# A change to a kernel

A Trainium2 kernel in raw Bass. Each change is traced through the code before it is run; then its result is given, and at the end why.

## The inputs

From the reference program:

~~~python
D_MODEL = 1024
BATCH = 1
SEQ = 256
DEPTH = 1
HEAD_DIM = 64
NSA_HEADS = 8
NSA_KV_GROUPS = 2
NSA_HPG = NSA_HEADS // NSA_KV_GROUPS
NSA_WIDTH = NSA_HEADS * HEAD_DIM
NSA_KV_COLS = NSA_KV_GROUPS * HEAD_DIM
FOX_HEADS = 8
FOX_WIDTH = FOX_HEADS * HEAD_DIM
CMP_BLOCK = 32
CMP_STRIDE = 16
CMP_HIDDEN = 256
SEL_BLOCK = 64
SEL_TOPN = 16
SEL_Q_BLOCK = 32
WINDOW = 512
Q_BLOCK = 128
N_EXPERTS = 32
TOP_K = 4
D_FF = D_MODEL
SWIGLU_LIMIT = 7.0
SWIGLU_ALPHA = 1.702
RMS_EPS = 1e-6
NEG_INF = -1e30
FORCED_SCORE = 1e9
S1 = NSA_WIDTH
S2 = S1 + 6 * NSA_KV_COLS
S3 = S2 + 3 * NSA_HEADS
S4 = S3 + 3 * FOX_WIDTH
S5 = S4 + FOX_HEADS
D_IN = S5 + 2 * D_MODEL
kernel_name = 'hybrid_nsa_fox_moe_block'
~~~

The reference program's inputs, by name, type and shape:

~~~text
x: float32 [1, 256, 1024]
g_attn: float32 [1, 1024]
w_in: float32 [1, 1024, 4896]
qn_nsa: float32 [1, 64]
kn_cmp: float32 [1, 64]
kn_sel: float32 [1, 64]
kn_win: float32 [1, 64]
pos_cmp_k: float32 [1, 32, 64]
w_ck1: float32 [1, 2048, 256]
b_ck1: float32 [1, 256]
w_ck2: float32 [1, 256, 64]
b_ck2: float32 [1, 64]
pos_cmp_v: float32 [1, 32, 64]
w_cv1: float32 [1, 2048, 256]
b_cv1: float32 [1, 256]
w_cv2: float32 [1, 256, 64]
b_cv2: float32 [1, 64]
b_nsa_gate: float32 [1, 24]
qn_fox: float32 [1, 64]
kn_fox: float32 [1, 64]
b_forget: float32 [1, 8]
w_up_nsa: float32 [1, 512, 1024]
w_up_fox: float32 [1, 512, 1024]
b_merge: float32 [1, 2048]
w_out: float32 [1, 1024, 1024]
g_mlp: float32 [1, 1024]
w_router: float32 [1, 1024, 32]
b_router: float32 [1, 32]
w_e_gate: float32 [1, 32, 1024, 1024]
b_e_gate: float32 [1, 32, 1024]
w_e_up: float32 [1, 32, 1024, 1024]
b_e_up: float32 [1, 32, 1024]
w_e_down: float32 [1, 32, 1024, 1024]
b_e_down: float32 [1, 32, 1024]
~~~

## The kernel

This version passes the check below. Parts that the changes do not touch are left out, as marked.

~~~python
from contextlib import ExitStack
import concourse.bass as bass
from concourse import mybir
ALU = mybir.AluOpType
ACT = mybir.ActivationFunctionType
F32 = mybir.dt.float32
F32R = mybir.dt.float32r
I32 = mybir.dt.int32
AX = mybir.AxisListType
P = 128
T = 256
NT = T // P
D = 1024
KD = D // P
# ... lines 15 to 19 left out
NC = 16
CMP_BLOCK, CMP_STRIDE = 32, 16
E = 32
C = 64
ROUNDS = T // C
TOPK = 4
# ... lines 26 to 32 left out
IN_HEADS = EX_SLOTS
STEPS = 4
# ... lines 35 to 41 left out
def build(nc, a, out):
    with ExitStack() as ctx:
        def sb(name, shape, dt=F32):
            return ctx.enter_context(nc.sbuf_tensor(name, shape, dt))
        def sem(name):
            return ctx.enter_context(nc.semaphore(name))
        banks = [ctx.enter_context(nc.psum_tensor(f"bank{i}", [P, 512], F32)) for i in range(4)]
        bank45 = ctx.enter_context(nc.psum_tensor("bank45", [P, 2, 512], F32))
        bank67 = ctx.enter_context(nc.psum_tensor("bank67", [P, 2, 512], F32))
        PJ = [banks[0], banks[1]]
        S = [banks[2], banks[3]]
        TB = [bank45[:, 0, :], bank45[:, 1, :]]
        OB = [bank67[:, 0, :], bank67[:, 1, :]]
        LAST_BANKS = [[OB, [banks[1], banks[2]]], [TB, [banks[3], banks[0]]]]
        LAST_DOWN = [banks[3], banks[0]]
        PROJ = [bank67[:, 0, :], bank67[:, 1, :], banks[2], banks[3]] + [banks[0], banks[1]] * 4
        LIFT = [banks[0], banks[1], banks[2], banks[3], bank67[:, 0, :], bank67[:, 1, :], banks[0], banks[1]]
        FIRST_LEAD = banks[2]
        LAST_TURN = [TB[0], banks[2]]
        with ExitStack() as parts:
            w_hi, w_lo = (parts.enter_context(nc.sbuf_tensor(n, [P, KD, 512], F32R)) for n in ("w_hi", "w_lo"))
            hT_hi, hT_lo = (parts.enter_context(nc.sbuf_tensor(n, [P, KD, T], F32R)) for n in ("hT_hi", "hT_lo"))
        ring = sb("ring", [P, EX_SLOTS, 4096])
        spare = sb("spare", [P, 2, 4096])
        x = sb("x", [P, NT, D])
        with ExitStack() as parts:
            oT_hi = parts.enter_context(nc.sbuf_tensor("oT_hi", [P, 4, 2, T], F32R))
        xn = sb("xn", [P, NT, D])
# ... lines 70 to 72 left out
        with ExitStack() as parts:
            parts.enter_context(nc.sbuf_tensor("expert_rows", [P, 1536], F32))
            bias_parts = parts.enter_context(nc.sbuf_tensor("bias_parts", [P, 2, 512], F32R))
        OT_PLACE = (0, 3, 1, 2)
        heads = sb("heads", [P, 7200])
        hT = heads[:, 4096:6144].rearrange("p (k t) -> p k t", t=T)
        e_bias = heads[:, 2048:3072].rearrange("p (m n) -> p m n", m=2)
        late = ring[:, 6, :]
        work = sb("work", [P, 2304])
# ... lines 82 to 85 left out
        w_r = sb("w_r", [P, KD, E])
        ident = sb("ident", [P, P])
        causal = sb("causal", [P, T])
        upto = sb("upto", [P, P])
        before = upto
        ones = sb("ones", [P, P])
# ... lines 92 to 94 left out
        slot_no = sb("slot_no", [P, C])
# ... lines 96 to 98 left out
        in_tile = sb("in_tile", [P, NT * E])
        round_off = sb("round_off", [P, ROUNDS])
        total_i = sb("total_i", [1, 3], I32)
        e_sel = sb("e_sel", [P, 2, 2 * C], F32R)
        sel_cols = sb("sel_cols", [P, 2, E])
        less_hi = sb("less_hi", [P, 1])
        gain_m = sb("gain_m", [P, KD])
# ... lines 106 to 131 left out
        ex_lead = [hflat_x[:, 512 * i:512 * i + 512].rearrange("p (k s) -> p k s", s=2 * C) for i in range(2)]
        ex_tail = hflat_x[:, 1024:1536].rearrange("p (k s) -> p k s", s=2 * C)
# ... lines 134 to 151 left out
        gate = sm_(48, "p (t n) -> p t n", t=NT)
# ... lines 153 to 158 left out
        above = sm_(64, "p (t e) -> p t e", t=NT)
        tot = sm_(8)
        b_router = sm_(E)
# ... lines 162 to 175 left out
        equal = work[:, 256:320].rearrange("p (t e) -> p t e", t=NT)
        count = work[:, 320:384].rearrange("p (t e) -> p t e", t=NT)
        chosen = work[:, 384:448].rearrange("p (t e) -> p t e", t=NT)
        comb = work[:, 448:512].rearrange("p (t e) -> p t e", t=NT)
        hot = work[:, 1536:1792].rearrange("p (t u s) -> p t u s", t=NT, u=2)
# ... lines 181 to 183 left out
        logits = work[:, 1472:1536].rearrange("p (t e) -> p t e", t=NT)
        x_in = [sem(f"x_in{t}") for t in range(NT)]
        vec_in, small_in, ebias_in, bdown_in, out_sent = map(sem, (
            "vec_in", "small_in", "ebias_in", "bdown_in", "out_sent"))
        gain_rows_in, kv_lead_in, w_c2_in, w_r_in = map(sem, ("gain_rows_in", "kv_lead_in", "w_c2_in", "w_r_in"))
        gain_turned, gain_kept = sem("gain_turned"), sem("gain_kept")
        ring_in = [sem(f"ring_in{i}") for i in range(EX_SLOTS)] + [sem("in_heads")]
        spare_in = [sem(f"spare_in{i}") for i in range(2)]
        vrow_set, pool_step, consts_made = map(sem, ("vrow_set", "pool_step", "consts_made"))
        mean_made, inv_made = sem("mean_made"), sem("inv_made")
        order_made = sem("order_made")
        v_step, a_step, v_loop_step = sem("vector_step"), sem("scalar_step"), sem("vector_loop_step")
        vec_turned, vec_kept = sem("vec_turned"), sem("vec_kept")
        xn_made, xn_turned, hT_made = sem("xn_made"), sem("xn_turned"), sem("hT_made")
        hT_hi_made, hT_lo_made = sem("hT_hi_made"), sem("hT_lo_made")
        hi_made, chunk_used = sem("hi_made"), sem("chunk_used")
        lo_made, lo_made_v = sem("low_made_by_gpsimd"), sem("low_made_by_vector")
        proj_done, proj_read_a, proj_read_v = sem("proj_done"), sem("proj_read_a"), sem("proj_read_v")
        gates_kept, gates_tanh, f_abs, f_exp, f_ln, f_neg = map(sem, (
            "gates_kept", "gates_tanh", "f_abs", "f_exp", "f_ln", "f_neg"))
        f_summed, f_placed = sem("f_summed"), sem("f_placed")
        kv_turned, blk_made, hid_done, hid_in, hid_tanh, hid_made, hid_rows, hid_turned = map(sem, (
            "kv_turned", "blk_made", "hid_done", "hid_in", "hid_tanh", "hid_made", "hid_rows", "hid_turned"))
        ck_done, ck_kept, ck_turned, ck_ready = map(sem, ("ck_done", "ck_kept", "ck_turned", "ck_ready"))
        turned, kept_a, kept_v = sem("turned"), sem("kept_a"), sem("kept_v")
        cs_done, cs_max, cs_exp, cp_made, cp_turned, cpT_made = map(sem, (
            "cs_done", "cs_max", "cs_exp", "cp_made", "cp_turned", "cpT_made"))
        s_done, s_max, p_made, p_scaled, p_turned, pT_made, o_done = map(sem, (
            "s_done", "s_max", "p_made", "p_scaled", "p_turned", "pT_made", "o_done"))
        merge_done, merge_made = sem("merge_done"), sem("merge_made")
        oT_hi_made, oT_lo_made, up_done, y_made, yT_hi_made, yT_lo_made, out_used, out_done = map(sem, (
            "oT_hi_made", "oT_lo_made", "up_done", "y_made", "yT_hi_made", "yT_lo_made", "out_used",
            "out_done"))
        squared, xn_ready, summed, lg_moved, lg_exp, comb_made = map(sem, ("squared", "xn_ready", "summed", "lg_moved", "lg_exp", "comb_made"))
        lg_done, sel_made, pos_done, route_made, comb_turned, combT_made = map(sem, (
            "lg_done", "sel_made", "pos_done", "route_made", "comb_turned", "combT_made"))
# ... lines 220 to 225 stand in the diff
        g_made, sig_made, up_read, eh_made, eh_turned, ehT_made = map(sem, (
            "g_made", "sig_made", "up_read", "eh_made", "eh_turned", "ehT_made"))
        y_kept, spread_done, added, rows_added = map(sem, (
            "y_kept", "spread_done", "added", "rows_added"))
        last_in = {m: sem(f"last_quarter_of_{m}_in") for m in ("up", "down")}
        last_down, last_spread, last_added = sem("last_down_half"), sem("last_spread"), sem("last_added")
        def gain_of(r):
            return vcol[:, r:r + 1]
        WIDE = [([q_tok[:, t, i] for t in range(NT)], qT[:, i, :], scaled[:, 16 + i:17 + i]) for i in range(4)] \
            + [([k[:, t] for t in range(NT)], kT, gain_of(row)) for k, kT, row in ((ks_tok, ksT, R_KS), (kw_tok, kwT, R_KW))]
        N_WIDE = len(WIDE)
        UNITS = [(fk_tok, fkT, 2 * i, gain_of(R_KF)) for i in range(4)] \
# ... lines 238 to 241 left out
        INVERTED = [rr[:, 0:1], rr[:, 1:2]] + [rrq[:, 0:G]] * 4 + [rrq] * 5 + [ck_r[0:NC, :], rrq] \
            + [rr[:, 0:1], rr[:, 1:2]]
# ... lines 244 to 268 left out
        for name, pieces, k, n in BLOCKS:
            s = slot_of[name]
            place = heads if s == IN_HEADS else ring[:, s, :]
# ... lines 272 to 276 left out
        MERGE, UP, OUT, N_PIECES = N_SPLIT, N_SPLIT + 16, N_SPLIT + 16 + KD, N_SPLIT + 16 + 2 * KD
# ... lines 278 to 297 left out
        def split_piece(j):
# ... lines 299 to 310 left out
            kk = j - OUT
# ... lines 312 to 323 left out
        def ex_place(m, h, u, first=False):
# ... lines 325 to 333 left out
        def col(ap, n):
            return ap.unsqueeze(2).to_broadcast([ap.shape[0], ap.shape[1], n])
        @block.sync
        def _(sp):
# ... lines 338 to 352 left out
            for r0, name in ((R_QN, "qn_nsa"), (R_KC, "kn_cmp"), (R_KS, "kn_sel"), (R_KW, "kn_win"),
                             (R_QF, "qn_fox"), (R_KF, "kn_fox")):
                n = G if r0 in (R_QN, R_KC, R_KS, R_KW) else 1
                sp.dma_start(vrow[r0:r0 + 1, 0:n * DH].rearrange("r (u d) -> r u d", u=n),
                             a[name].unsqueeze(1).to_broadcast([1, n, DH])).then_inc(vec_in, 16)
# ... lines 358 to 361 left out
            def load_late():
                sp.dma_start(w_c2[:, 0, :, :], a["w_ck2"][0].rearrange("(c p) n -> p c n", p=P)).then_inc(w_c2_in, 16)
                sp.dma_start(w_c2[:, 1, :, :], a["w_cv2"][0].rearrange("(c p) n -> p c n", p=P)).then_inc(w_c2_in, 16)
                sp.dma_start(w_r[:, :, :], a["w_router"][0].rearrange("(k p) n -> p k n", p=P)).then_inc(w_r_in, 16)
                sp.dma_start(gain_m[:, :].rearrange("p (h k) -> p h k", h=2),
                             a["g_mlp"][0].rearrange("(h p k) -> p h k", h=2, p=P)).then_inc(gain_in, 16)
# ... lines 368 to 378 left out
            def load_spares():
                for h in range(2):
                    sp.dma_start(spare[:, h, :], source("gate", h, E - STEPS)).then_inc(spare_in[h], 16)
# ... lines 382 to 387 left out
            def expert_body(base, u, last=False, ends=False):
# ... lines 389 to 397 left out
                for i, (m, h, back) in enumerate(BODY):
                    if last and m == "gate":
                        continue
                    place = ex_place(m, h, u - back)
                    first = isinstance(it, int) and it == 1
# ... lines 403 to 405 left out
                    elif first and (m, h) == ("up", 0):
                        sp.wait_ge(half_done["gate"], 1)
# ... lines 408 to 450 left out
            sp.wait_ge(half_done["gate"], total)
            load_quarters("down", E - 1, ex_place("down", 1, STEPS - 1))
            xo = x[:, :, :].rearrange("p t (h c n) -> p t h c n", h=2, c=2)
            for c in range(2):
                for t in range(NT):
                    sp.wait_ge(last_added, 2 * NT * c + 2 * t + 2)
                    dst = out[0, P * t:P * t + P, :].rearrange("p (h c n) -> p h c n", h=2, c=2)
                    sp.dma_start(dst[:, :, c, :], xo[:, t, :, c, :]).then_inc(out_sent, 16)
            sp.wait_ge(out_sent, 64)
        @block.gpsimd
        def _(pool):
            n = [0]
            def step(ins):
                n[0] += 1
                ins.then_inc(pool_step, 1)
                pool.wait_ge(pool_step, n[0])
# ... lines 467 to 494 left out
            def invert():
# ... lines 496 to 498 left out
                nc.gpsimd.tensor_tensor(r, r, minus_half[0:r.shape[0], 0:r.shape[1]], ALU.pow).then_inc(inv_made, 1)
# ... lines 500 to 529 left out
        def _(act):
            n = [0]
            def step(ins):
                n[0] += 1
                ins.then_inc(a_step, 1)
                act.wait_ge(a_step, n[0])
# ... lines 536 to 547 left out
            def keep_high_tile(t, j):
                act.wait_ge(hT_made, 2 * t + j + 1)
                k, q = slice(4 * j, 4 * j + 4), slice(P * t, P * t + P)
                nc.scalar.activation(hT_hi[:, k, q], hT[:, k, q], ACT.Copy).then_inc(hT_hi_made, 1)
# ... lines 552 to 567 left out
            def keep_unit_a(n):
                act.wait_ge(turned, n + 1)
                if n < N_WIDE:
                    _, dst, gain = WIDE[n]
                    ins = nc.scalar.activation(dst, TB[0][:, 0:T], ACT.Copy, scale=gain)
                else:
                    _, dst, h0, gain = UNITS[n - N_WIDE]
# ... lines 575 to 585 left out
            for i in range(12):
# ... lines 587 to 607 left out
                elif b == 1:
# ... lines 609 to 611 left out
                    if t == 1:
                        act.wait_ge(gates_kept, 2)
                        nc.scalar.activation(gate[:, :, :], gates[:, :, 0:24], ACT.Tanh, scale=0.5).then_inc(gates_tanh, 1)
# ... lines 615 to 667 left out
            for kk in range(4, KD):
                act.wait_ge(out_used, kk - 3)
# ... lines 670 to 676 left out
            for t in range(NT):
                act.wait_ge(inv_made, N_INV - NT + t + 1)
# ... lines 679 to 684 left out
            def keep_hot(done):
                act.wait_ge(hotw_turned, done)
                nc.scalar.activation(hotT, bank45[:, 1, 0:T].rearrange("p (t q) -> p t q", t=NT), ACT.Copy).then_inc(hotT_made, 1)
            def keep_y(done):
                act.wait_ge(mat_done["down"], done)
                nc.scalar.activation(e_y, banks[3][:, :], ACT.Copy).then_inc(y_kept, 1)
# ... lines 691 to 709 left out
        def _(dve):
            n = [0]
            def step(ins):
                n[0] += 1
                ins.then_inc(v_step, 1)
                dve.wait_ge(v_step, n[0])
            n_inv = [0]
            def row_mean(t):
                dve.wait_ge(squared, t + 1)
                nc.vector.tensor_scalar(rr[:, t:t + 1], ss[:, t:t + 1], 1.0 / D, EPS, ALU.mult, ALU.add).then_inc(mean_made, 1)
            def norm_row_tile(t):
                n_inv[0] += 1
                dve.wait_ge(inv_made, n_inv[0])
                nc.vector.tensor_scalar(xn[:, t, :], x[:, t, :], rr[:, t:t + 1], None, ALU.mult).then_inc(xn_made, 1)
            def keep_hT_tile(gain_col, bank_list, base, t, js=(0, 1)):
                for j in js:
                    dve.wait_ge(xn_turned, base + 2 * t + j + 1)
                    nc.vector.tensor_tensor(hT[:, 4 * j:4 * j + 4, P * t:P * t + P],
                                            bank_list[2 * t + j][:, :].rearrange("p (k q) -> p k q", k=4),
                                            col(vcol[:, gain_col + 4 * j:gain_col + 4 * j + 4], P), ALU.mult).then_inc(hT_made, 1)
# ... lines 730 to 733 left out
            nc.vector.tensor_copy(vcol[:, R_GA:R_GA + KD], TB[0][:, 0:KD]).then_inc(gain_kept, 1)
            dve.wait_ge(gain_kept, 1)
            keep_hT_tile(R_GA, [PJ[0], PJ[1], S[0], S[1]], 0, 0)
            def keep_low_tile(t, js=(0, 1)):
                q = slice(P * t, P * t + P)
                for j in js:
# ... lines 740 to 742 left out
                    nc.vector.tensor_tensor(hT_lo[:, ks, q], hT[:, ks, q], hT_hi[:, ks, q], ALU.subtract).then_inc(hT_lo_made, 1)
# ... lines 744 to 757 left out
            def head_mean(i, n_heads):
# ... lines 759 to 761 left out
                nc.vector.tensor_scalar(rrq[:, 0:n_heads], ssq[:, 0:n_heads], 1.0 / DH, EPS, ALU.mult, ALU.add).then_inc(mean_made, 1)
                n_inv[0] += 1
            def head_scale(i, c0, n_heads, dst):
                dve.wait_ge(inv_made, n_inv[0])
                nc.vector.tensor_tensor(dst, PROJ[i][:, c0:c0 + n_heads * DH].rearrange("p (h d) -> p h d", d=DH),
                                        col(rrq[:, 0:n_heads], DH), ALU.mult).then_inc(proj_read_v, 1)
# ... lines 768 to 777 left out
            def make_blocks(v):
                dve.wait_ge(kv_turned, v + 1)
                tb = TB[v].rearrange("p (g t) -> p g t", g=G)
                for par in range(2):
                    lo = 64 * par
                    for half in range(2):
# ... lines 784 to 787 left out
                        dst = blk[v][lo:lo + 64, 8 * half:8 * half + 8, :, 0:NC - 1].rearrange("p m g i -> p g i m")
# ... lines 789 to 804 left out
            def scale_q(t):
                dve.wait_ge(inv_made, n_inv[0])
# ... lines 807 to 817 left out
            nc.vector.tensor_copy(hid_a, S[0][:, 0:P]).then_inc(hid_rows, 1)
# ... lines 819 to 835 left out
            def keep_unit(n):
                dve.wait_ge(turned, n + 1)
                if n < N_WIDE:
                    _, dst, gain = WIDE[n]
                    ins = nc.vector.tensor_scalar(dst, TB[1][:, 0:T], gain, None, ALU.mult)
                else:
                    _, dst, h0, gain = UNITS[n - N_WIDE]
# ... lines 843 to 849 left out
            nc.vector.scalar_tensor_tensor(out=hflat, in0=hid_b, scalar=1.0, in1=hid_a, op0=ALU.add, op1=ALU.mult).then_inc(hid_made, 1)
            head_scale(7, 0, HF, fk_tok[:, 1, :, 0:DH])
            dve.wait_ge(f_summed, 1)
            nc.vector.tensor_tensor(before[:, :], upto[:, :], ident[:, :], ALU.subtract).then_inc(order_made, 1)
            nc.vector.tensor_copy(b_router, OB[0][:, 32:64])
            nc.vector.tensor_copy(fk_tok[:, :, :, DH], OB[0][:, 0:16].rearrange("p (t h) -> p t h", t=NT)).then_inc(f_placed, 1)
# ... lines 856 to 864 left out
            nc.vector.tensor_scalar(ck_r[0:NC, :], ck_ss[0:NC, :], 1.0 / DH, EPS, ALU.mult, ALU.add).then_inc(mean_made, 1)
# ... lines 866 to 868 left out
            dve.wait_ge(inv_made, n_inv[0] - 1)
            nc.vector.tensor_tensor(ck64.rearrange("p (g d) -> p g d", g=G), S[1][0:NC, 0:P].rearrange("p (g d) -> p g d", g=G),
                                    col(ck_r[0:NC, :], DH), ALU.mult)
            nc.vector.tensor_copy(vc16, S[1][0:NC, P:2 * P]).then_inc(ck_kept, 1)
# ... lines 873 to 894 left out
            nc.vector.tensor_tensor(c3, c3, col(csum, NC), ALU.subtract).then_inc(cs_max, 1)
# ... lines 896 to 905 left out
            nc.vector.tensor_tensor(c3, c3, col(csum, NC), ALU.mult).then_inc(cp_made, 1)
            keep_unit(9)
            dve.wait_ge(cp_turned, 1)
            nc.vector.tensor_copy(cpT, S[1][:, 0:T].rearrange("p (t q) -> p t q", t=NT)).then_inc(cpT_made, 1)
            keep_unit(11)
            keep_unit(13)
            def row_max(i, u):
# ... lines 913 to 919 left out
                nc.vector.tensor_tensor_reduce(sm[u][:, P:384], S[u][:, P:384], mask[:, :], scale, -NEG * 2,
                                               ALU.add, ALU.min, nmx[:, u, 1:2]).then_inc(s_max, 1)
            def keep_pT(m):
                dve.wait_ge(p_turned, m + 1)
                nc.vector.tensor_copy(prT[m % 2], TB[m % 2][:, 0:384]).then_inc(pT_made, 1)
# ... lines 925 to 962 left out
            for c in range(KD):
# ... lines 964 to 966 left out
                step(nc.vector.scalar_tensor_tensor(out=nsa, in0=mergeT[:, c, :], scalar=1.0, in1=nsa, op0=ALU.add, op1=ALU.mult))
                nc.vector.tensor_tensor(nsa, tmp_up, nsa, ALU.add).then_inc(y_made, 1)
# ... lines 969 to 973 left out
            step(nc.vector.tensor_reduce(sel_cols[:, :, :], ident[:, :].rearrange("p (h q e) -> p h e q", h=2, q=2), AX.X, ALU.add))
            step(nc.vector.tensor_reduce(less_hi[:, :], ident[:, :].rearrange("p (h q e) -> p h q e", h=2, q=2)[:, :, 1, :],
                                         AX.XY, ALU.add))
            step(nc.vector.tensor_scalar(less_hi[:, :], less_hi[:, :], -1.0, None, ALU.mult))
            for e in range(2):
                last = nc.vector.tensor_copy(e_sel[:, e, :].rearrange("p (h s) -> p h s", h=2),
                                             sel_cols[:, :, e:e + 1].to_broadcast([P, 2, C]))
                last.then_inc(sel_ready, 1)
# ... lines 982 to 984 left out
            for m in range(2):
                nc.vector.scalar_tensor_tensor(out=bias_parts[:, m, :], in0=bias_hi[:, m, :], scalar=less_hi[:, 0:1],
                                               in1=e_bias[:, m, :], op0=ALU.mult, op1=ALU.add).then_inc(bias_made, 1)
                dve.wait_ge(bias_made, m + 1)
            keep_low(dve, nc.vector, OUT + 6, lo_made_v)
            keep_low(dve, nc.vector, OUT + 7, lo_made_v)
            def add_out(t, h):
                return nc.vector.scalar_tensor_tensor(out=x[:, t, 512 * h:512 * h + 512], in0=(S, TB)[t][h][:, :], scalar=0.5,
                                                      in1=x[:, t, 512 * h:512 * h + 512], op0=ALU.mult, op1=ALU.add)
            def mean_of(t):
                nc.vector.tensor_scalar(rr[:, t:t + 1], ss[:, t:t + 1], 1.0 / D, EPS, ALU.mult, ALU.add).then_inc(mean_made, 1)
                n_inv[0] += 1
            dve.wait_ge(out_done, 1)
            add_out(0, 0)
            add_out(0, 1).then_inc(summed, 1)
            dve.wait_ge(last_half, 1)
            add_out(1, 0).then_inc(summed, 1)
            out_banks = [PJ[0], PJ[1], OB[0], OB[1]]
# ... lines 1003 to 1046 stand in the diff
            for t in range(NT):
                last = nc.vector.tensor_tensor(rt[:, :, :, t], above[:, t, :].unsqueeze(1).to_broadcast([P, ROUNDS, E]),
                                               col(round_off[:, :], E), ALU.add)
# ... lines 1050 to 1055 stand in the diff
            for r in range(2, ROUNDS):
                step(nc.vector.scalar_tensor_tensor(out=tot[:, 1:2], in0=tot[:, 0:1], scalar=float(C * r), in1=tot[:, 1:2],
                                                    op0=ALU.is_gt, op1=ALU.add))
            step(nc.vector.tensor_scalar(tot[:, 2:3], tot[:, 1:2], float(E), float(E), ALU.mult, ALU.add))
            nc.vector.tensor_scalar(tot[:, 3:4], tot[:, 2:3], -1.0, None, ALU.add)
            step(nc.vector.tensor_scalar(tot[:, 4:5], tot[:, 2:3], -float(E), None, ALU.add))
            nc.vector.tensor_copy(total_i[:, :], tot[0:1, 2:5]).then_inc(route_made, 1)
            def expert(it, u, first, ends=False):
                k = [0]
                def chain(ins):
                    k[0] += 1
                    ins.then_inc(v_loop_step, 1)
                    dve.wait_ge(v_loop_step, it * CHAIN + k[0])
                rv = route[:, :].rearrange("p (s j) -> p s j", j=4)
                rcols = rv[:, it:it + 4, :] if isinstance(it, int) else rv[:, bass.ds(it, 4), :]
# ... lines 1071 to 1077 stand in the diff
                        for i in range(2):
                            j = 4 * (2 + i) + t
                            last = nc.vector.tensor_scalar(hot[:, t, i, :], slot_no[:, :], now[:, j:j + 1], None, ALU.is_equal)
                        last.then_inc(hot_made, 1)
                if not first:
                    dve.wait_ge(hotw_turned, it)
                for t in range(NT):
                    last = nc.vector.tensor_scalar(hotw[:, t, :, :], slot_no[:, :].unsqueeze(1).to_broadcast([P, 2, C]),
                                                   now[:, t:t + 1], now[:, 2 + t:3 + t], ALU.is_equal, ALU.mult)
                last.then_inc(hotw_made, 1)
                if not first and not ends:
                    next_sel(it, u)
                dve.wait_ge(mat_done["gate"], it + 1)
                nc.vector.tensor_scalar(e_g, banks[1][:, :], LIMIT, None, ALU.min).then_inc(g_made, 1)
                if not first:
                    add_rows(it - 1, 2 if ends else 4)
                dve.wait_ge(mat_done["up"], it + 1)
                if ends:
                    dve.wait_ge(sig_made, it + 1)
                    for i in range(2):
                        rows_u, rows_g, rows_s, up = (w.rearrange("q (p k) -> q p k", k=4)[:, :, 2 * i:2 * i + 2]
                                                      for w in (e_u, e_g, e_sig, banks[2][:, :]))
                        step(nc.vector.tensor_scalar(rows_u, up, LIMIT, -LIMIT, ALU.min, ALU.max))
                        step(nc.vector.scalar_tensor_tensor(out=rows_u, in0=rows_u, scalar=1.0, in1=rows_g, op0=ALU.add, op1=ALU.mult))
# ... lines 1102 to 1104 left out
                nc.vector.tensor_scalar(e_u, banks[2][:, :], LIMIT, -LIMIT, ALU.min, ALU.max).then_inc(up_read, 1)
                dve.wait_ge(up_read, it + 1)
                dve.wait_ge(g_made, it + 1)
                chain(nc.vector.scalar_tensor_tensor(out=e_u, in0=e_u, scalar=1.0, in1=e_g, op0=ALU.add, op1=ALU.mult))
# ... lines 1109 to 1112 left out
            def keep_hT(done):
                dve.wait_ge(eh_turned, done)
                nc.vector.tensor_copy(e_hT, bank45[:, 0, :].rearrange("p (k h s) -> p k h s", h=2, s=C)).then_inc(ehT_made, 1)
            def next_sel(it, u):
                e1 = (it + 1) & (E - 1)
                sel = sel_cols[:, :, e1:e1 + 1] if isinstance(e1, int) else sel_cols[:, :, bass.ds(e1, 1)]
                dve.wait_ge(half_done["up"], it)
                nc.vector.tensor_copy(e_sel[:, (u + 1) % 2, :].rearrange("p (h s) -> p h s", h=2),
                                      sel.to_broadcast([P, 2, C])).then_inc(sel_ready, 1)
            def keep_x(i, u):
                if u % 2 == 0:
# ... lines 1124 to 1132 stand in the diff
                    t, h = j // 2, j % 2
                    dve.wait_ge(spread_done, i * 4 + j + 1)
# ... lines 1135 to 1142 stand in the diff
            dve.wait_ge(route_made, 1)
            total = dve.value_load(total_i[0:1, 0:1], min_val=E, max_val=ROUNDS * E)
            for u in range(1, STEPS):
                expert(u, u, False)
            more = dve.value_load(total_i[0:1, 2:3], min_val=0, max_val=ROUNDS * E - E)
            last_base = dve.snap(dve.to_reg(more + (E - STEPS)), min_val=E - STEPS, max_val=ROUNDS * E - STEPS)
            with dve.Fori(STEPS, last_base, STEPS) as base:
# ... lines 1150 to 1153 left out
            for i in range(2):
                dve.wait_ge(eh_turned, total + i)
                nc.vector.tensor_copy(e_hT[:, 2 * i:2 * i + 2], LAST_TURN[i][:, 256 * i:256 * i + 256].rearrange(
                    "p (k h s) -> p k h s", h=2, s=C)).then_inc(ehT_made, 1)
            add_rows(last_base + (STEPS - 2), 4, 2)
            for c in range(2):
                for t in range(NT):
                    for h in range(2):
                        dve.wait_ge(last_spread, 2 * NT * c + 2 * t + h + 1)
                        o = 512 * h + 256 * c
                        nc.vector.tensor_tensor(x[:, t, o:o + 256], x[:, t, o:o + 256], LAST_BANKS[c][t][h][:, 256 * c:256 * c + 256],
                                                ALU.add).then_inc(last_added, 1)
        @block.tensor
        def _(pe):
            mm = nc.tensor.matmul
            def turn_rows(src, t, bank_list):
                for j in range(2):
                    for k in range(4):
                        c = P * (4 * j + k)
                        last = nc.tensor.transpose(bank_list[2 * t + j][:, P * k:P * k + P], src[:, t, c:c + P], ident[:, :])
                    last.then_inc(xn_turned, 1)
            pe.wait_ge(consts_made, 1)
            for _ in range(10):
                mm(OB[0][:, 0:P], ident[:, :], ident[:, :], start=True, stop=True)
            pe.wait_ge(gain_rows_in, 16)
            nc.tensor.transpose(TB[0][:, 0:KD], vrow[0:KD, :], ident[0:KD, 0:KD]).then_inc(gain_turned, 1)
# ... lines 1180 to 1216 left out
            def turn_heads(n):
# ... lines 1218 to 1222 left out
                else:
                    src, dst, h0, gain = UNITS[n - N_WIDE]
# ... lines 1225 to 1249 left out
            nc.tensor.transpose(TB[0][:, 0:R_ALL], vrow[:, :], ident[0:R_ALL, 0:R_ALL]).then_inc(vec_turned, 1)
# ... lines 1251 to 1276 left out
            nc.tensor.transpose(S[0][:, P:2 * P], hid_a, ident[:, :]).then_inc(hid_turned, 1)
# ... lines 1278 to 1282 left out
            mm(OB[0][:, 8:16], upto[:, :], fb[:, 1, :], start=False, stop=True).then_inc(f_summed, 1)
# ... lines 1284 to 1305 left out
            mm(S[1][:, 0:P], spread[:, :], vc16, start=True, stop=True).then_inc(ck_turned, 1)
# ... lines 1307 to 1355 left out
            def scores(i):
                if i < 8:
# ... lines 1358 to 1362 left out
                    for u in range(2):
                        mm(S[u][:, P:384], qT[rows_of(u), i % 4, P:T], kT[rows_of(u), :], start=True, stop=True).then_inc(s_done, 1)
                    return
                for u in range(2):
# ... lines 1367 to 1369 left out
                    mm(S[u][:, P:384], fqT[:, h, P:T], fkT[:, h, :], start=True, stop=True).then_inc(s_done, 1)
# ... lines 1371 to 1438 left out
            def out_piece(kk, t, halves=(0, 1)):
                q, w = slice(P * t, P * t + P), quarter(OUT + kk)
                for h in halves:
                    ps = (S, TB)[t][h][:, :].rearrange("p (a b) -> p a b", b=P)
                    hs = slice(4 * h, 4 * h + 4)
                    mm(ps, yT_hi[:, kk, q], w_hi[:, hs, w], start=(kk == 0), stop=False)
                    mm(ps, yT_lo[:, kk, q], w_hi[:, hs, w], start=False, stop=False)
                    last = mm(ps, yT_hi[:, kk, q], w_lo[:, hs, w], start=False, stop=(kk == KD - 1))
                return last
            for kk in range(4):
                pe.wait_ge(yT_lo_made, kk + 1)
                if kk == 0:
                    pe.wait_ge(yT_lo_made, 4)
                pe.wait_ge(*low_done(OUT + kk + 1))
                out_piece(kk, 0)
                out_piece(kk, 1).then_inc(out_used, 1)
            pe.wait_ge(yT_lo_made, KD)
            for kk in range(4, KD):
                pe.wait_ge(*low_done(OUT + kk + 1))
                last = out_piece(kk, 0)
            last.then_inc(out_done, 1)
            for kk in range(4, KD):
                last = out_piece(kk, 1, (0,))
            last.then_inc(last_half, 1)
            def turn_sums(t, j):
                for k in range(4):
                    c = P * (4 * j + k)
                    last = nc.tensor.transpose(turned_banks[2 * t + j][:, P * k:P * k + P], x[:, t, c:c + P], ident[:, :])
                last.then_inc(xn_turned, 1)
            pe.wait_ge(summed, 1)
            turn_sums(0, 0)
            turn_sums(0, 1)
            for kk in range(4, KD):
                last = out_piece(kk, 1, (1,))
            last.then_inc(out_done, 1)
            def router(t, j):
                pe.wait_ge(hT_made, 4 + 2 * t + j + 1 if t else 6)
                for k in range(4 * j, 4 * j + 4):
                    last = mm(PJ[0][:, E * t:E * t + E], hT[:, k, P * t:P * t + P], w_r[:, k, :], start=(k == 0), stop=(k == KD - 1))
                return last
            pe.wait_ge(summed, 2)
            turn_sums(1, 0)
            pe.wait_ge(w_r_in, 16)
            router(0, 0)
            pe.wait_ge(summed, 3)
            turn_sums(1, 1)
            router(0, 1).then_inc(lg_done, 1)
            router(1, 0)
            router(1, 1).then_inc(lg_done, 1)
# ... lines 1488 to 1501 stand in the diff
                for k in range(4):
                    c = P * (4 * half + k)
                    for t in range(NT):
                        last = mm(bank[:, P * k:P * k + P], xn[:, t, c:c + P], hot[:, t, :, :].rearrange("p u s -> p (u s)"),
                                  start=(t == 0), stop=(t == NT - 1))
                last.then_inc(gathered, 1)
            def product(m, h, bank, lhs, it, base, u, first=False, in_last=False):
                place = ex_place(m, h, u, first)
                if in_last and place in LEFT_OUT:
                    pe.wait_ge(spare_in[h], 16)
                    w = spare[:, h, :].rearrange("p (k n) -> p k n", k=4)
                else:
# ... lines 1514 to 1524 stand in the diff
                        last = mm(bank[C * half:C * half + C, :], lhs(kk), w[:, k, 512 * half:512 * half + 512],
                                  start=(kk == 0 and m == "down"), stop=(kk == KD - 1))
                last.then_inc((half_done, mat_done)[h][m], 1)
            def scatter(i, t, biases=False):
                if biases and t == 0:
                    pe.wait_ge(combT_made, 1)
                    pe.wait_ge(bdown_in, 16)
                if t == 0:
                    pe.wait_ge(y_kept, i + 1)
                    pe.wait_ge(hotT_made, i + 1)
                    if not (isinstance(i, int) and i == 0):
                        pe.wait_ge(rows_added, i * 2)
                for h in range(2):
                    if t == 1:
                        pe.wait_ge(added, i * 2 + h + 1)
                    if biases:
                        mm(bank67[:, h, :], combT[:, t, :], b_down[:, 512 * h:512 * h + 512], start=True, stop=False)
                    mm(bank67[:, h, :], hotT[C * h:C * h + C, t, :], e_y[C * h:C * h + C, :], start=not biases, stop=True).then_inc(spread_done, 1)
            def x_of(u):
                c = C * (u % 2)
                return lambda kk: (ex_lead[(u // 2) % 2][:, kk, c:c + C] if kk < 4 else ex_tail[:, kk - 4, c:c + C])
            def h_of(kk):
                return e_hT[:, kk % 4, kk // 4, :]
            def turn_hot(done):
                pe.wait_ge(hotw_made, done)
                for t in range(NT):
                    last = nc.tensor.transpose(bank45[:, 1, P * t:P * t + P], hotw[:, t, :, :].rearrange("p u s -> p (u s)"), ident[:, :])
                last.then_inc(hotw_turned, 1)
            def turn_h(done):
                pe.wait_ge(eh_made, done)
                for k in range(4):
                    last = nc.tensor.transpose(bank45[:, 0, P * k:P * k + P], e_h[:, P * k:P * k + P], ident[:, :])
# ... lines 1557 to 1567 stand in the diff
                    gather(None, 1, False)
                elif u % 2 and not (in_last and u == STEPS - 1):
                    gather(it + 3, 0, True)
                if not first:
                    turn_hot(it)
# ... lines 1573 to 1580 stand in the diff
                product("up", 0, banks[2], x_of(u), it, base, u, first, in_last)
                ends = in_last and u == STEPS - 1
                if not first and not ends:
                    scatter(it - 1, 1, isinstance(it, int) and it == 3)
# ... lines 1585 to 1598 stand in the diff
            last_step = pe.value_load(total_i[0:1, 1:2], min_val=E - 1, max_val=ROUNDS * E - 1)
            for u in range(1, STEPS):
                expert(0, u)
            more = pe.value_load(total_i[0:1, 2:3], min_val=0, max_val=ROUNDS * E - E)
            last_base = pe.snap(pe.to_reg(more + (E - STEPS)), min_val=E - STEPS, max_val=ROUNDS * E - STEPS)
            with pe.Fori(STEPS, last_base, STEPS) as base:
                for u in range(STEPS):
# ... lines 1606 to 1609 left out
            keep_warm(2, banks[1])
            for i in range(2):
                pe.wait_ge(eh_made, total + i)
                for k in range(2 * i, 2 * i + 2):
                    last = nc.tensor.transpose(LAST_TURN[i][:, P * k:P * k + P], e_h[:, P * k:P * k + P], ident[:, :])
# ... lines 1615 to 1618 left out
            for h in range(2):
                place = ex_place("down", h, STEPS - 1)
                s, nth = EX_ORDER[place % EX_SLOTS], place // EX_SLOTS + 1 - left_out(place)
                w_last.append((s, n_in[s] + 16 * nth + last_base * (16 * fills // STEPS)))
            def last_product(h, k, c):
                w = ring[:, w_last[h][0], :].rearrange("p (k n) -> p k n", k=4)
                for half in range(2):
                    o = 512 * half + 256 * c
                    last = mm(LAST_DOWN[c][C * half:C * half + C, 256 * c:256 * c + 256], h_of(4 * h + k), w[:, k, o:o + 256],
# ... lines 1628 to 1639 left out
            pe.wait_ge(last_in["down"], 16)
# ... lines 1641 to 1670 left out
~~~

## The check

Each version is built for the chip and then run in the instruction-level simulator with its race detector on. The run must end, and the outputs must be finite and agree with the reference within bounds. A version can fail by a data race, a semaphore race, a deadlock, NaN or inf, wrong values, a read of memory that it has not written, or a refusal by the build. The simulator fills memory that was never written with NaN and refuses most reads of bytes that still belong to an earlier tile. The race detector takes semaphore waits and drains, with what follows from them, as order. Queue order serves between TensorE's matmuls and transposes, except in the row-tile case below; on another engine it does not order a compute instruction's write after an earlier compute instruction's read, whatever the distance. It also counts as data races, when nothing orders them, two engines on one PSUM bank and 32-partition quadrant, reads included; two matmuls from different row tiles of one tiling mode into one bank and quadrant; and two Pool instructions in which different Q7 cores both read or both write the same 16 partitions, the cores being counted from each operand's start partition. A wait on an engine's compute instruction covers its earlier compute instructions. Most reads of SBUF or PSUM bytes last written under another tensor's name are refused, padding included.

## Change 1, to the kernel above

~~~diff
--- before.py
+++ after.py
@@ -220,6 +220,7 @@
         hot_made, gathered, ex_made = sem("hot_made"), sem("gathered"), sem("ex_made")
         bias_hi_made, bias_made, sel_ready, gain_in = map(sem, ("bias_hi_made", "bias_made", "sel_ready", "gain_in"))
         last_half, load_counted = sem("last_out_half"), sem("load_counted")
+        first_gathered, first_rows = sem("first_rows_gathered"), sem("first_rows_made")
         hotw_made, hotw_turned, hotT_made = sem("hotw_made"), sem("hotw_turned"), sem("hotT_made")
         half_done = {m: sem(f"expert_{m}_half_done") for m in ("gate", "up", "down")}
         mat_done = {m: sem(f"expert_{m}_done") for m in ("gate", "up", "down")}
@@ -1003,44 +1004,54 @@
             keep_hT_tile(R_GM, out_banks, 4, 0)
             dve.wait_ge(squared, NT + 1)
             mean_of(0)
+            inverted_0 = n_inv[0]
             dve.wait_ge(out_done, 2)
             add_out(1, 1).then_inc(summed, 1)
             keep_hT_tile(R_GM, out_banks, 4, 1)
             dve.wait_ge(squared, NT + 2)
             mean_of(1)
+            def choose(t):
+                dve.wait_ge(lg_done, t + 1)
+                step(nc.vector.scalar_tensor_tensor(out=logits[:, t, :], in0=PJ[0][:, E * t:E * t + E], scalar=rr[:, t:t + 1],
+                                                    in1=b_router, op0=ALU.mult, op1=ALU.add))
+                step(nc.vector.max(top8[:, t, :], logits[:, t, :]))
+                fourth = top8[:, t, TOPK - 1:TOPK].to_broadcast([P, E])
+                nc.vector.tensor_tensor(equal[:, t, :], logits[:, t, :], fourth, ALU.is_equal)
+                step(nc.vector.tensor_tensor(above[:, t, :], logits[:, t, :], fourth, ALU.is_gt))
+                step(nc.vector.tensor_reduce(tot[:, t:t + 1], above[:, t, :], AX.X, ALU.add))
+                step(nc.vector.tensor_tensor_scan(count[:, t, :], in_tile[:, 0:E], equal[:, t, :], tot[:, t:t + 1], ALU.mult, ALU.add))
+                step(nc.vector.scalar_tensor_tensor(out=count[:, t, :], in0=count[:, t, :], scalar=float(TOPK), in1=equal[:, t, :],
+                                                    op0=ALU.is_le, op1=ALU.mult))
+                nc.vector.tensor_tensor(chosen[:, t, :], above[:, t, :], count[:, t, :], ALU.add).then_inc(sel_made, 1)
+            def place(t):
+                dve.wait_ge(pos_done, t + 1)
+                step(nc.vector.scalar_tensor_tensor(out=above[:, t, :], in0=TB[t][:, 0:E], scalar=1.0, in1=chosen[:, t, :],
+                                                    op0=ALU.add, op1=ALU.mult))
+                nc.vector.scalar_tensor_tensor(out=hot[:, t, :, :], in0=slot_no[:, :].unsqueeze(1).to_broadcast([P, 2, C]), scalar=1.0,
+                                               in1=above[:, t, 0:2].unsqueeze(2).to_broadcast([P, 2, C]),
+                                               op0=ALU.add, op1=ALU.is_equal).then_inc(hot_made, 1)
+            def keep_first(half):
+                dst, bank = (ex_lead[0], ex_tail)[half], (FIRST_LEAD, banks[0])[half]
+                for k in range(4):
+                    dve.wait_ge(first_gathered, 4 * half + k + 1)
+                    nc.vector.tensor_tensor(dst[:, k:k + 1, :], bank[:, P * k:P * k + P].rearrange("p (k s) -> p k s", k=1),
+                                            col(gain_m[:, 4 * half + k:4 * half + k + 1], 2 * C), ALU.mult).then_inc(first_rows, 1)
+            dve.wait_ge(inv_made, inverted_0)
+            choose(0)
             dve.wait_ge(inv_made, n_inv[0])
-            dve.wait_ge(lg_done, 2)
-            for t in range(NT):
-                last = nc.vector.scalar_tensor_tensor(out=logits[:, t, :], in0=PJ[0][:, E * t:E * t + E], scalar=rr[:, t:t + 1],
-                                                      in1=b_router, op0=ALU.mult, op1=ALU.add)
-            step(last)
-            for t in range(NT):
-                last = nc.vector.max(top8[:, t, :], logits[:, t, :])
-            step(last)
-            fourth = top8[:, :, TOPK - 1:TOPK].to_broadcast([P, NT, E])
-            nc.vector.tensor_tensor(equal, logits, fourth, ALU.is_equal)
-            step(nc.vector.tensor_tensor(above[:, :, :], logits, fourth, ALU.is_gt))
+            choose(1)
+            dve.wait_ge(sel_made, 2)
+            place(0)
+            place(1)
             nc.vector.tensor_tensor(lg[:, :, :], logits, top8[:, :, 0:1].to_broadcast([P, NT, E]), ALU.subtract).then_inc(lg_moved, 1)
-            step(nc.vector.tensor_reduce(tot[:, 0:2], above[:, :, :], AX.X, ALU.add))
-            nc.vector.tensor_scalar(tot[:, 2:4], tot[:, 0:2], -1.0, float(TOPK), ALU.mult, ALU.add)
-            step(nc.vector.tensor_tensor_scan(work[:, 320:384], in_tile[:, :], work[:, 256:320], 0.0, ALU.mult, ALU.add))
-            step(nc.vector.tensor_tensor(count, count, col(tot[:, 2:4], E), ALU.is_le))
-            step(nc.vector.tensor_tensor(count, count, equal, ALU.mult))
-            nc.vector.tensor_tensor(chosen, above[:, :, :], count, ALU.add).then_inc(sel_made, 1)
-            dve.wait_ge(sel_made, 1)
+            dve.wait_ge(gain_in, 16)
+            keep_first(0)
             dve.wait_ge(lg_exp, 1)
             step(nc.vector.tensor_tensor(comb, lg[:, :, :], chosen, ALU.mult))
             step(nc.vector.tensor_reduce(tot[:, 4:6], comb, AX.X, ALU.add))
             step(nc.vector.reciprocal(tot[:, 6:8], tot[:, 4:6]))
             nc.vector.tensor_tensor(comb, comb, col(tot[:, 6:8], E), ALU.mult).then_inc(comb_made, 1)
             dve.wait_ge(comb_made, 1)
-            dve.wait_ge(pos_done, 1)
-            step(nc.vector.scalar_tensor_tensor(out=above[:, :, :], in0=TB[1][:, 0:NT * E].rearrange("p (t e) -> p t e", t=NT),
-                                                scalar=1.0, in1=chosen, op0=ALU.add, op1=ALU.mult))
-            for t in range(NT):
-                nc.vector.scalar_tensor_tensor(out=hot[:, t, :, :], in0=slot_no[:, :].unsqueeze(1).to_broadcast([P, 2, C]), scalar=1.0,
-                                               in1=above[:, t, 0:2].unsqueeze(2).to_broadcast([P, 2, C]),
-                                               op0=ALU.add, op1=ALU.is_equal).then_inc(hot_made, 1)
             steps = ROUNDS * E
             nc.vector.memset(route[:, steps * 4:], 0.0)
             rt = route[:, 0:steps * 4].rearrange("p (r e j) -> p r e j", r=ROUNDS, e=E)
@@ -1050,6 +1061,7 @@
             for t in range(NT):
                 last = nc.vector.tensor_copy(rt[:, :, :, 2 + t], comb[:, t, :].unsqueeze(1).to_broadcast([P, ROUNDS, E]))
             step(last)
+            keep_first(1)
             dve.wait_ge(load_counted, 1)
             step(nc.vector.tensor_reduce(tot[:, 0:1], S[1][:, 0:E], AX.X, ALU.max))
             step(nc.vector.tensor_scalar(tot[:, 1:2], tot[:, 0:1], float(C), None, ALU.is_gt))
@@ -1071,7 +1083,7 @@
                 chain(nc.vector.tensor_copy(now.rearrange("p (s j) -> p s j", j=4), rcols))
                 if not first:
                     keep_hT(it)
-                if not ends:
+                if not first and not ends:
                     keep_x(it, u)
                 if u % 2 == 0:
                     for t in range(NT):
@@ -1124,9 +1136,8 @@
                     dst, c = ex_tail, 4
                 else:
                     dst, c = ex_lead[((u + 1) // 2) % 2], 0
-                dve.wait_ge(gathered, i + 2)
-                bank = FIRST_LEAD if isinstance(i, int) and i < 0 else banks[0]
-                nc.vector.tensor_tensor(dst, bank[:, :].rearrange("p (k s) -> p k s", s=2 * C),
+                dve.wait_ge(gathered, i)
+                nc.vector.tensor_tensor(dst, banks[0][:, :].rearrange("p (k s) -> p k s", s=2 * C),
                                         col(gain_m[:, c:c + 4], 2 * C), ALU.mult).then_inc(ex_made, 1)
             def add_rows(i, end=4, first=0):
                 for j in range(first, end):
@@ -1135,8 +1146,6 @@
                     ins = nc.vector.tensor_tensor(x[:, t, 512 * h:512 * h + 512], x[:, t, 512 * h:512 * h + 512],
                                                   bank67[:, j % 2, :], ALU.add)
                     ins.then_inc(added if t == 0 else rows_added, 1)
-            dve.wait_ge(gain_in, 16)
-            keep_x(-1, -1)
             dve.wait_ge(comb_turned, 1)
             nc.vector.tensor_copy(combT, OB[1][0:E, 0:T].rearrange("p (t q) -> p t q", t=NT)).then_inc(combT_made, 1)
             expert(0, 0, True)
@@ -1488,14 +1497,30 @@
             def keep_warm(n, bank=S[0]):
                 for _ in range(n):
                     mm(bank[:, 0:P], ident[:, :], ones[:, :], start=True, stop=True)
-            keep_warm(11)
+            def first_bias():
+                pe.wait_ge(bias_made, 2)
+                pe.wait_ge(sel_ready, 1)
+                mm(banks[1][:, :], e_sel[:, 0, :], bias_parts[:, 0, :], start=True, stop=False)
             pe.wait_ge(sel_made, 1)
             pe.wait_ge(order_made, 1)
-            mm(TB[1][:, 0:E], before[:, :], chosen[:, 0, :], start=True, stop=True)
-            mm(TB[1][:, E:2 * E], ones[:, :], chosen[:, 0, :], start=True, stop=False)
-            mm(TB[1][:, E:2 * E], before[:, :], chosen[:, 1, :], start=False, stop=True).then_inc(pos_done, 1)
+            mm(TB[0][:, 0:E], before[:, :], chosen[:, 0, :], start=True, stop=True).then_inc(pos_done, 1)
+            mm(TB[1][:, 0:E], ones[:, :], chosen[:, 0, :], start=True, stop=False)
             mm(S[1][:, 0:E], ones[:, :], chosen[:, 0, :], start=True, stop=False)
-            mm(S[1][:, 0:E], ones[:, :], chosen[:, 1, :], start=False, stop=True).then_inc(load_counted, 1)
+            first_bias()
+            keep_warm(2)
+            pe.wait_ge(sel_made, 2)
+            mm(TB[1][:, 0:E], before[:, :], chosen[:, 1, :], start=False, stop=True).then_inc(pos_done, 1)
+            def gather_first(half):
+                bank = (FIRST_LEAD, banks[0])[half]
+                for t in range(NT):
+                    if half == 0:
+                        pe.wait_ge(hot_made, t + 1)
+                    for k in range(4):
+                        c = P * (4 * half + k)
+                        last = mm(bank[:, P * k:P * k + P], xn[:, t, c:c + P], hot[:, t, :, :].rearrange("p u s -> p (u s)"),
+                                  start=(t == 0 and k == 0), stop=(t == NT - 1))
+                        if t == NT - 1:
+                            last.then_inc(first_gathered, 1)
             def gather(n, half, newest, bank=banks[0]):
                 if newest:
                     pe.wait_ge(hot_made, n)
@@ -1514,11 +1539,13 @@
                     s, nth = EX_ORDER[place % EX_SLOTS], place // EX_SLOTS + 1 - (left_out(place) if in_last else 0)
                     pe.wait_ge(ring_in[s], n_in[s] + 16 * nth + base * (16 * fills // STEPS))
                     w = ring[:, s, :].rearrange("p (k n) -> p k n", k=4)
-                if h == 0 and m != "down":
+                if h == 0 and m != "down" and not (first and m == "gate"):
                     pe.wait_ge(sel_ready, it + 1)
                     mm(bank[:, :], e_sel[:, u % 2, :], bias_parts[:, (m == "up") * 1, :], start=True, stop=False)
                 for k in range(4):
                     kk = 4 * h + k
+                    if first and m == "gate":
+                        pe.wait_ge(first_rows, kk + 1)
                     if in_last and u == STEPS - 1 and (m, kk) == ("up", 6):
                         pe.wait_ge(last_in["up"], 16)
                     for half in range(2):
@@ -1557,11 +1584,14 @@
                 last.then_inc(eh_turned, 1)
             def expert(base, u, first=False, in_last=False):
                 it = base + u
-                if u % 2 == 0:
-                    pe.wait_ge(ex_made, it + 1)
+                if u % 2 == 0 and not first:
+                    pe.wait_ge(ex_made, it - 1)
                 if not first:
                     pe.wait_ge(g_made, it)
                 product("gate", 0, banks[1], x_of(u), it, base, u, first, in_last)
+                if first:
+                    gather_first(1)
+                    turn_weights()
                 if not first:
                     turn_h(it)
                 if u % 2 == 0 and not first:
@@ -1573,8 +1603,8 @@
                     pe.wait_ge(ehT_made, it)
                     product("down", 0, banks[3], h_of, it - 1, base, u - 1, False, in_last)
                     product("down", 1, banks[3], h_of, it - 1, base, u - 1, False, in_last)
-                if u % 2 == 0:
-                    pe.wait_ge(ex_made, it + 2)
+                if u % 2 == 0 and not first:
+                    pe.wait_ge(ex_made, it)
                 product("gate", 1, banks[1], x_of(u), it, base, u, first, in_last)
                 if not first:
                     scatter(it - 1, 0, isinstance(it, int) and it == 3)
@@ -1585,14 +1615,14 @@
                 product("up", 1, banks[2], x_of(u), it, base, u, first, in_last)
                 if ends:
                     scatter(it - 1, 1)
+            def turn_weights():
+                mm(S[1][:, 0:E], ones[:, :], chosen[:, 1, :], start=False, stop=True).then_inc(load_counted, 1)
+                pe.wait_ge(comb_made, 1)
+                for t in range(NT):
+                    last = nc.tensor.transpose(OB[1][0:E, P * t:P * t + P], comb[:, t, :], ident[:, :])
+                last.then_inc(comb_turned, 1)
             pe.wait_ge(xn_ready, 1)
-            pe.wait_ge(comb_made, 1)
-            for t in range(NT):
-                last = nc.tensor.transpose(OB[1][0:E, P * t:P * t + P], comb[:, t, :], ident[:, :])
-            last.then_inc(comb_turned, 1)
-            gather(2, 0, True, FIRST_LEAD)
-            gather(None, 1, False)
-            pe.wait_ge(bias_made, 2)
+            gather_first(0)
             expert(0, 0, True)
             pe.wait_ge(route_made, 1)
             total = pe.value_load(total_i[0:1, 0:1], min_val=E, max_val=ROUNDS * E)
~~~

### Trace

1. Hunks in order.
- Semaphores `first_gathered` and `first_rows` are added.
- Vector routing becomes per tile: `choose(t)`, `place(t)`, `keep_first(half)`. It touches `PJ[0]`, `TB[t]`, `banks[2]`, `banks[0]`, and columns of `tot`, `count`, `hot`. `sel_made` and `hot_made` are now counted per tile.
- `keep_first(1)` is placed before the `load_counted` wait.
- `keep_x` is skipped for the first expert and its wait becomes `gathered >= i`. The call `keep_x(-1, -1)` goes.
- The PE position matmuls are split over `TB[0]` and `TB[1]`. `first_bias` and `gather_first` are added and `keep_warm(11)` becomes 2.
- `product` waits on `first_rows` in the first gate and skips its bias there.
- The `ex_made` waits are lowered by two. `turn_weights` moves inside the first expert.

2. Semaphore counts. Formerly two initial gathers raised `gathered` to 2; now they raise `first_gathered` to 8. In a middle trip at it=1, PE runs `gather(it + 3, 0, True)`, so `gathered` becomes 1, and `keep_x(1, 1)` waits for 1. That makes `ex_made` 1. PE at it=2 waits `it - 1` = 1, runs its half-1 gather (`gathered` 2), `keep_x(2, 2)` waits for 2, and the later wait `ex_made >= it` = 2 is met. The pattern keeps the same difference in the loop.

3. Is there a cycle in the first expert? PE needs `sel_made` 1, which `choose(0)` gives; then `sel_made` 2 from `choose(1)`; then `hot_made` 1 and 2 from `place`, fed by `pos_done` 1 and 2. `gather_first(0)` raises `first_gathered` to 4, `keep_first(0)` raises `first_rows` to 4, and gate half 0 runs. `gather_first(1)` follows and raises it to 8. `turn_weights` waits `comb_made`, which Vector makes after `keep_first(0)`, without needing half 1. Vector then runs `keep_first(1)` and waits `load_counted`, incremented at the start of `turn_weights`. Gate half 1 waits `first_rows` 5 to 8. No cycle appears.

4. Accumulation bits. `mm(TB[1][:, 0:E], ones, chosen[:, 0], start=True)` opens the group, and the tile-1 matmul adds later. `keep_warm(2)` writes `S[0]`, which is `banks[2]`, so it leaves the groups in `TB[1]`, `S[1]` and `banks[1]` alone. In `gather_first`, only t=0, k=0 has `start`. The Trainium skill's PSUM page says this clears the whole bank's bits, so k=1..3 overwrite at t=0 and add at t=1. The values are right.

5. `first_bias` writes `banks[1]`, which served as `PJ[1]`. Its reader is `keep_hT_tile(R_GM, out_banks, 4, 0)`, with `hT_made` up to 6. PE has waited for `sel_made` 1, a later Vector increment, which covers that read. `TB[0]` and `TB[1]` were last read by `add_out(1, 0)` and `add_out(1, 1)`, covered by `summed` 2 and 3. Those writes are ordered.

6. The scan takes `tot[:, t:t+1]` as its initial value with `in_tile[:, 0:E]`. If the left-out fill has zero in column 0, the initial count is multiplied away. For a row without ties, the fourth value still has count 1 and passes `is_le` 4, while a kept initial of 3 gives 4 and passes too. Only ties would differ. The fill is not printed, and ordinary rows do not depend on it. `inverted_0` records `n_inv` after `mean_of(0)`, so the rr[0] read is ordered.

7. What orders the first read in `choose(0)`? It reads `PJ[0][:, 0:E]` after `dve.wait_ge(lg_done, t + 1)`, that is `lg_done >= 1`. The removed line was `dve.wait_ge(lg_done, 2)`. PE's order is:
- `router(0, 1).then_inc(lg_done, 1)`, giving 1
- `router(1, 0)`, after `hT_made >= 7`
- `router(1, 1).then_inc(lg_done, 1)`, after `hT_made >= 8`
Both later calls write `PJ[0][:, E:2E]`, in the same bank and on all 128 partitions.

8. Could Vector's earlier waits hold it back? Vector raises `hT_made` to 7 and 8 in `keep_hT_tile(R_GM, out_banks, 4, 1)`, then waits `squared` NT+2, runs `mean_of(1)`, and waits `inv_made >= inverted_0`. These come from the squared sums and from Pool's inverse. None of them waits for the tile-1 router matmuls. In the other direction, `router(1, 1)` waits only for `hT_made` 8, which precedes `choose(0)`. Nothing puts its four matmuls before or after the Vector read. The columns differ, but the PSUM page says a collision goes by bank and quadrant, so disjoint columns do not help. This is a conflict between a TensorE write and a Vector read.

9. The same fault in `gather_first(0)`. At t=1, each k increments `first_gathered` by itself. `keep_first(0)` waits `4 * half + k + 1`, so after count 1 it reads `banks[2][:, 0:128]` while PE's k=1 matmul writes `banks[2][:, 128:256]`. No wait stands between the k matmuls. This is a second bank conflict, and the third is in `gather_first(1)` on `banks[0]` with counts 5 to 8. `place(0)` is different: it reads `TB[0]` while PE writes `TB[1]`, and those are separate banks.

10. Reuse of SBUF rows. `hot` is rewritten by Vector in expert 0, after `keep_first(1)` waited for `first_gathered` 8, so PE's reads are complete. PE's next write to `banks[0]` in `gather` at it=1 waits for that new `hot_made` 3, later than Vector's reads there. These close.

11. Weighing: the counts, accumulation groups and progress hold. The order of `choose(0)` against `router(1, 0)` and `router(1, 1)` in bank `PJ[0]` is missing on every schedule. It is met first, before the k-by-k reads of `banks[2]` and `banks[0]`. The forecast is a data race in the form of a PSUM bank conflict.

Verdict before the run: it fails with a data race (chance of passing: 4 in 100).

### Result

The version failed with a data race.

~~~text
PsumBankConflict: PSUM bank conflict (core 0): DVE READ(bank0) and the earlier PE WRITE(bank0) both use PSUM bank 0, partitions 0-31, and nothing orders them: the earlier instruction is PE instruction #1353 and engine DVE is only synchronized with PE instructions through #1345.
Prior Instruction I-4427 :  PE Matmult out=[dt.float32@bank0_set+32:[[512, 128], [1, 32]]] in=[dt.float32@w_r_set+224:[[256, 128], [1, 32]], dt.float32@heads_set+6016:[[7200, 128], [1, 128]]] start_tensor_calc=False stop_tensor_calc=True tile_size=(128, 128) tile_position=(0, 0)  update:S[lg_done]++1
Current Instruction I-2008 : DVE TensorScalarPtr wait:S[lg_done]>=1 out=[dt.float32@work_set+1472:[[2304, 128], [1, 32]]] in=[dt.float32@bank0_set:[[512, 128], [1, 32]], dt.float32@small_set+2:[[760, 128], [1, 1]], dt.float32@small_set+400:[[760, 128], [1, 32]]] op0=AluOpType.mult reverse0=False op1=AluOpType.add reverse1=False apply_transpose=False is_tensor_scalar_addr=False is_scalar_tensor_tensor=True is_tensor_tensor_scan=False negate_second_output=False  update:S[vector_step]++1
~~~

## Trying a fix

Steps 7 and 8 found it. DVE I-2008, the first read in `choose(0)`, waits `lg_done>=1`, which covers PE #1345; the eight matmuls of `router(1, 0)` and `router(1, 1)` end at #1353, I-4427, at bank0+32. Step 9's reads in `keep_first` have the same fault.

~~~diff
--- before.py
+++ after.py
@@ -1013,5 +1013,5 @@
             def choose(t):
                 dve.wait_ge(lg_done, t + 1)
-                step(nc.vector.scalar_tensor_tensor(out=logits[:, t, :], in0=PJ[0][:, E * t:E * t + E], scalar=rr[:, t:t + 1],
+                step(nc.vector.scalar_tensor_tensor(out=logits[:, t, :], in0=(PJ[0], OB[0])[t][:, 0:E], scalar=rr[:, t:t + 1],
                                                     in1=b_router, op0=ALU.mult, op1=ALU.add))
                 step(nc.vector.max(top8[:, t, :], logits[:, t, :]))
@@ -1033,6 +1033,6 @@
             def keep_first(half):
                 dst, bank = (ex_lead[0], ex_tail)[half], (FIRST_LEAD, banks[0])[half]
+                dve.wait_ge(first_gathered, half + 1)
                 for k in range(4):
-                    dve.wait_ge(first_gathered, 4 * half + k + 1)
                     nc.vector.tensor_tensor(dst[:, k:k + 1, :], bank[:, P * k:P * k + P].rearrange("p (k s) -> p k s", k=1),
                                             col(gain_m[:, 4 * half + k:4 * half + k + 1], 2 * C), ALU.mult).then_inc(first_rows, 1)
@@ -1484,5 +1484,5 @@
                 pe.wait_ge(hT_made, 4 + 2 * t + j + 1 if t else 6)
                 for k in range(4 * j, 4 * j + 4):
-                    last = mm(PJ[0][:, E * t:E * t + E], hT[:, k, P * t:P * t + P], w_r[:, k, :], start=(k == 0), stop=(k == KD - 1))
+                    last = mm((PJ[0], OB[0])[t][:, 0:E], hT[:, k, P * t:P * t + P], w_r[:, k, :], start=(k == 0), stop=(k == KD - 1))
                 return last
             pe.wait_ge(summed, 2)
@@ -1520,6 +1520,5 @@
                         last = mm(bank[:, P * k:P * k + P], xn[:, t, c:c + P], hot[:, t, :, :].rearrange("p u s -> p (u s)"),
                                   start=(t == 0 and k == 0), stop=(t == NT - 1))
-                        if t == NT - 1:
-                            last.then_inc(first_gathered, 1)
+                last.then_inc(first_gathered, 1)
             def gather(n, half, newest, bank=banks[0]):
                 if newest:
~~~

Tile 1's logits move to `OB[0]`, whose last reader is covered by `hT_made` 7, so `choose(0)` keeps its early start. `PJ[1]` would not do, since `first_bias` overwrites it before `choose(1)`. Each half of the first gather now signals once, with counts 1 and 2, after its bank's last write, while `first_rows` stays at eight. The main risk is SBUF aliasing of `ex_lead` or `lg` in left-out lines, now met earlier. Chance of passing: 77 in 100.

The patched version stopped with an error in the simulator.

~~~text
RuntimeError: I-4442: start=False matmul into bank2 outside an open accumulation group in that PSUM bank (none started, already stopped, or the data belongs to another group): missing start=True?
~~~

### A second try, on top of the first

The bank conflict is gone; the run now meets a fault of the change that it hid, and the first patch did not touch it. I-4442 is a `start=False` matmul into bank2, outside an open group. In `gather_first(0)` the only start is at t=0, k=0, so all four column blocks of `FIRST_LEAD` share one group. At t=1, `stop=(t == NT - 1)` is true for every k. The k=0 matmul therefore ends the group, and k=1 comes with `start=False` into a stopped group; it is likely I-4442. Step 4 looked at the start bits alone. The repair tried here stops the group only at its last matmul, t=1 and k=3. Four starts are no cure: each clears the bank's bits, so t=1 would overwrite. `gather_first(1)` shares the line and is mended with it.

~~~diff
--- before.py
+++ after.py
@@ -1519,5 +1519,5 @@
                         c = P * (4 * half + k)
                         last = mm(bank[:, P * k:P * k + P], xn[:, t, c:c + P], hot[:, t, :, :].rearrange("p u s -> p (u s)"),
-                                  start=(t == 0 and k == 0), stop=(t == NT - 1))
+                                  start=(t == 0 and k == 0), stop=(t == NT - 1 and k == 3))
                 last.then_inc(first_gathered, 1)
             def gather(n, half, newest, bank=banks[0]):
~~~

Each half is now one group of eight matmuls, opened once and stopped once, with `first_gathered` raised by the matmul that stops it. At t=0 the cleared bits make every block overwrite, and at t=1 every block adds. The groups in `TB[1]`, `S[1]` and `banks[1]` open once, and no other printed matmul starts one in those banks before they stop. What remains is SBUF aliasing in left-out lines, since the run ended before the new expert order. Chance of passing: 80 in 100.

The patched version passed the check.

The run confirms one logits bank per tile, one signal per half and one stop per bank. It tests no hunk alone and was not made on a chip. The first patch cures the bank conflict; the second puts right the group's stop, which the simulator refused. Together they give up the k-by-k overlap of `keep_first` with the last matmuls of the gather; no other printed place needs mending. "t=1 would overwrite" is false for k=3: its start comes last, so its bits stay set and t=1 would add. The first try also says that `first_bias` overwrites `PJ[1]` before `choose(1)`. Nothing orders the two, so it may also come during or after that read; the missing order is enough to rule `PJ[1]` out.

## Why change 1 failed

The first deciding rule comes from the message and the PSUM page: two engines may not use one bank and 32-partition quadrant at once, even at disjoint columns. Before the change, the removed `dve.wait_ge(lg_done, 2)` held the reads of both tiles until the router was done, and `keep_x` waited for a whole gathered half.

The second rule comes from the simulator's message: a `start=False` matmul without `skip_group_check` needs an open accumulation group in its bank. The earlier `gather` keeps t innermost, so each column block starts and stops a group of its own.

By the Trainium skill's PSUM page, overlapping accesses on a chip raise `PSUM_COLLISION` and readers mostly get wrong data, so a chip would be exposed to the first fault too (not run). The same page says that setting `last_mm` has no observable effect there, so the early stop alone would likely leave the sums right.

The trace in hindsight. The forecast was right. Steps 7 and 8 decided it and name the reported pair.

Step 1 is wrong that `hot_made` is "now" counted per tile: the removed loop already raised it once per tile, and only `sel_made` changed its count. What is new for `hot_made` is that `gather_first(0)` waits tile by tile.

Step 4 reasons rightly about the cleared bits, but it passes over `stop=(t == NT - 1)`, which the simulator refused once the first fault was gone.

Step 10 is false in "that new `hot_made` 3": `gather(it + 3, 0, True)` at it=1 waits for 4. Its conclusion holds, since 4 is later still.

Step 9 overstates "counts 5 to 8". After 8 all those matmuls are done, so only the reads after 5, 6 and 7 can meet a PE write. Its second fault is otherwise sound, though no message reports it. The patched version lacks it: `first_gathered` rises once per half, after the last matmul into the bank.

Step 6 rested on the left-out fill of `in_tile`. The runs do not settle that; the patched version keeps the scan.

To carry over. When a wait for all tiles is split into one per tile, or a read is moved to follow each chunk, check that the producer's remaining TensorE writes go to another PSUM bank (or quadrant) or are ordered against the read by some other wait, since disjoint columns of one bank do not separate them. When several column blocks are made to share one start, check that on each set of partitions only the last matmul of them all carries the stop.
